# A change to a kernel

A Trainium2 kernel in Tile for eight cores. Each change is traced through the code before it is run; then its result is given, and at the end why.

## The inputs

From the reference program:

~~~python
D_MODEL = 1024
BATCH = 1
SEQ = 256
DEPTH = 1
DA_HEAD_DIM = 128
DA_HEADS = D_MODEL // (2 * DA_HEAD_DIM)
SW_HEAD_DIM = 64
SW_HEADS = D_MODEL // SW_HEAD_DIM
SW_KV_HEADS = SW_HEADS // 8
WINDOW = 128
Q_BLOCK = 128
N_EXPERTS = 32
TOP_K = 4
D_FF = D_MODEL
SWIGLU_LIMIT = 7.0
SWIGLU_ALPHA = 1.702
MOE_BLOCK = 256
LN_EPS = 1e-5
DEEPNORM_ALPHA = (2.0 * DEPTH) ** 0.25
DEEPNORM_BETA = (8.0 * DEPTH) ** -0.25
NEG_INF = -1e30
DA_QK_COLS = DA_HEADS * 2 * DA_HEAD_DIM
DA_V_COLS = DA_HEADS * 2 * DA_HEAD_DIM
SW_Q_COLS = SW_HEADS * SW_HEAD_DIM
SW_KV_COLS = SW_KV_HEADS * SW_HEAD_DIM
D_IN = 2 * DA_QK_COLS + DA_V_COLS + SW_Q_COLS + 2 * SW_KV_COLS + 2 * D_MODEL
kernel_name = 'hybrid_diffattn_swa_moe_deepnorm'
_drawn_inputs = setup_float32
def setup_float32(seed: int = 0) -> dict:
    key = jax.random.key(0)
    ks = jax.random.split(key, 14)
    f32 = jnp.float32
    x = jax.random.normal(ks[0], (BATCH, SEQ, D_MODEL), f32)
    col_scale = jnp.concatenate([
        jnp.ones((2 * DA_QK_COLS,), f32),
        jnp.full((DA_V_COLS,), DEEPNORM_BETA, f32),
        jnp.ones((SW_Q_COLS + SW_KV_COLS,), f32),
        jnp.full((SW_KV_COLS,), DEEPNORM_BETA, f32),
        jnp.ones((2 * D_MODEL,), f32)])
    w_in = jax.random.normal(ks[1], (DEPTH, D_MODEL, D_IN), f32) * (D_MODEL ** -0.5) * col_scale
    w_o = jax.random.normal(ks[2], (DEPTH, D_MODEL, D_MODEL), f32) * (D_MODEL ** -0.5) * DEEPNORM_BETA
    lambda_qk = jax.random.normal(ks[3], (DEPTH, 4, DA_HEAD_DIM), f32) * 0.1
    subln_g = 1.0 + 0.02 * jax.random.normal(ks[4], (DEPTH, 2 * DA_HEAD_DIM), f32)
    sinks = 0.5 * jax.random.normal(ks[5], (DEPTH, SW_HEADS), f32)
    ln_g = 1.0 + 0.02 * jax.random.normal(ks[6], (DEPTH, 2, D_MODEL), f32)
    ln_b = 0.02 * jax.random.normal(ks[7], (DEPTH, 2, D_MODEL), f32)
    w_router = jax.random.normal(ks[8], (DEPTH, D_MODEL, N_EXPERTS), f32) * (D_MODEL ** -0.5)
    b_router = 0.01 * jax.random.normal(ks[9], (DEPTH, N_EXPERTS), f32)
    w_up = jax.random.normal(ks[10], (DEPTH, N_EXPERTS, D_MODEL, 2 * D_FF), f32) * (D_MODEL ** -0.5) * DEEPNORM_BETA
    b_up = 0.01 * jax.random.normal(ks[11], (DEPTH, N_EXPERTS, 2 * D_FF), f32)
    w_down = jax.random.normal(ks[12], (DEPTH, N_EXPERTS, D_FF, D_MODEL), f32) * (D_FF ** -0.5) * DEEPNORM_BETA
    b_down = 0.01 * jax.random.normal(ks[13], (DEPTH, N_EXPERTS, D_MODEL), f32)
    return {'x': x, 'w_in': w_in, 'w_o': w_o, 'lambda_qk': lambda_qk, 'subln_g': subln_g,
            'sinks': sinks, 'ln_g': ln_g, 'ln_b': ln_b, 'w_router': w_router, 'b_router': b_router,
            'w_up': w_up, 'b_up': b_up, 'w_down': w_down, 'b_down': b_down}
def setup_float32(seed=0):
    import zlib
    import numpy as np
    out = dict(_drawn_inputs(seed))
    spreads = {}
    factors = {'subln_g': 22.805, 'sinks': 37.13, 'b_router': 7.803, 'b_up': 26.671, 'b_down': 8.0}
    for name, (base, spread) in spreads.items():
        noise = np.random.default_rng([zlib.crc32(name.encode()), seed]).standard_normal(out[name].shape)
        drawn = base * np.exp(spread * noise) if base else spread * noise
        out[name] = jnp.asarray(drawn.astype(out[name].dtype))
    for name, factor in factors.items():
        out[name] = (out[name] * factor).astype(out[name].dtype)
    return out
def setup_inputs():
    return {k: jnp.asarray(v).astype(jnp.bfloat16) for k, v in setup_float32(0).items()}
~~~

## The kernel

This version passes the check below. Parts that the changes do not touch are left out, as marked.

~~~python
from contextlib import ExitStack
import ml_dtypes
import numpy as np
import concourse.bass as bass
import concourse.tile as tile
from concourse import mybir
from concourse.dve_ops import TENSOR_MUL_SAT
ACTF = mybir.ActivationFunctionType
ALU = mybir.AluOpType
AX = mybir.AxisListType
BF = mybir.dt.bfloat16
F32 = mybir.dt.float32
I32 = mybir.dt.int32
ENG = mybir.EngineType
GROUPS = [list(range(8))]
D = 1024
EPS = 1e-5
ALPHA = 2.0 ** 0.25
NEG = -1e30
CAP = 256
PARTS = ((0, 512), (512, 256), (768, 256))
def input_shard_spec():
    ax = ("core_a", "core_b", "hbm")
    return {
        "w_o": (None, ("core_a", "core_b"), None),
        "w_up": (None, ax, None, None),
        "b_up": (None, ax, None),
        "w_down": (None, ax, None, None),
        "b_down": (None, ax, None),
    }
def _tables():
    p = np.arange(128)
    u = np.arange(32)
    sel1 = (u[None, :] == (2 * (p % 16) + (p // 16) % 2)[:, None]).astype(np.float64)
    sel2 = [(u[None, :] == (2 * (p % 16) + q)[:, None]).astype(np.float64) for q in range(2)]
    e4 = np.zeros((128, 128))
    e4[:4] = (p[None, :] // 32 == np.arange(4)[:, None])
    cb = np.concatenate([sel1, sel2[0], sel2[1], e4], axis=1).astype(ml_dtypes.bfloat16)
    same = ((p[:, None] % 32 == p[None, :] % 32) / 1024.0).astype(np.float32)
    scal = np.zeros((8, 2), np.float32)
    alibi = np.zeros((8, 4, 5, 384), np.float32)
    for c in range(8):
        h, qb = c // 2, c % 2
        scal[c] = (-128.0 * qb, 128.0 - 128.0 * qb)
        slopes = [2.0 ** (-8.0 * (h + 1) / 4)] + [2.0 ** (-8.0 * (4 * h + j + 1) / 16) for j in range(4)]
        for t, s in enumerate(slopes):
            hi = np.float32(np.float32(s).astype(ml_dtypes.bfloat16))
            lo = np.float32(s) - hi
            alibi[c, 0:2, t, 0:128] = p + 128 * qb
            alibi[c, 0, t, 128:] = -hi
            alibi[c, 1, t, 128:] = -lo
            alibi[c, 2, t, 0:128] = hi
            alibi[c, 3, t, 0:128] = lo
            alibi[c, 2:4, t, 128:] = np.arange(256)
    return cb, same, scal, alibi.astype(ml_dtypes.bfloat16)
def kernel(tc: tile.TileContext, ins: dict, outs: list) -> None:
    nc = tc.nc
# ... lines 58 to 64 left out
    with ExitStack() as stack:
# ... lines 66 to 68 left out
        act = sb.tile([128, 8, CAP], BF, name="act")
        yT = sb.tile([128, 8, CAP], BF, name="yT")
        bupt = sb.tile([128, 2 * D], BF, name="bupt")
        bsel = sb.tile([128, 4, CAP], BF, name="bsel")
        c7 = sb.tile([128, 1], F32, name="c7")
        y2 = sb.tile([128, D], BF, name="y2")
        c119 = sb.tile([128, 1], F32, name="c119")
        rcv = sb.tile([128, D], BF, name="rcv")
        hall = sb.tile([128, 2, D], BF, name="hall")
        gsel = sb.tile([128, 8], F32, name="gsel")
        rc = sb.tile([128, 2048], BF, name="rc")
# ... lines 80 to 84 left out
        def bank(i, shape, dtype=F32):
            return ps.tile(shape, dtype, tag=f"b{i}", name=f"b{i}")
        persistent = {"cb", "ident", "strict", "ones", "iota", "same", "mhalf", "wr", "br", "bdn", "x32",
                      "lng", "hb", "hah", "hal", "ahi", "alo"}
        live = {"pool": p1}
        def T(shape, dtype, name):
            pool = sb if name in persistent else live["pool"]
            return pool.tile(shape, dtype, name=name)
        pid_s = nc.sync.partition_id()
# ... lines 94 to 97 left out
        nc.gpsimd.memset(ones[:], 1.0)
        ident = T([128, 128], BF, "ident")
        nc.gpsimd.affine_select(ident[:], ones[:, 0:128], pattern=[[-1, 128]], compare_op=ALU.is_equal, fill=0.0,
                                base=0, channel_multiplier=1)
        ident = ident[:]
        mhalf = T([128, 1], F32, "mhalf")
        nc.vector.memset(mhalf[:], -0.5)
        junk = T([128, 1], F32, "junk")
        nc.scalar.activation(junk[:], mhalf[:], ACTF.Exp)
        dist = p1.tile([128, 256], F32, tag="dist", name="dist")
        nc.gpsimd.iota(dist[:], pattern=[[-1, 256]], base=0, channel_multiplier=1,
                       allow_small_or_imprecise_dtypes=True)
        kpad = T([128, 2, 256], BF, "kpad")
        nc.vector.memset(kpad[:], 0.0)
        nc.vector.memset(c119[:], 7.0 * 1.702)
        nc.vector.memset(c7[:], 7.0)
        nc.vector.memset(bupt[:], 0.0)
        nc.vector.memset(bupt[32:33, 1::2], 1.0)
        onef = T([1, 128], F32, "onef")
        nc.vector.memset(onef[:], 1.0)
        xs = p1.tile([128, 2, D], BF, tag="xs", name="xs")
# ... lines 119 to 125 left out
        lamt = p1.tile([1, 512], BF, tag="lamt", name="lamt")
# ... lines 127 to 131 left out
        seg = {}
        def load_seg(name, base):
            t = T([128, 8, 256], BF, "w_" + name)
            if name == "kv":
                nc.sync.dma_start(out=t[:], in_=wv[:, :, 4096:4352])
            else:
                nc.sync.dma_start(out=t[:], in_=wv[:, :, bass.ds(h_s * 256 + base, 256)])
            seg[name] = t
# ... lines 140 to 157 left out
        nc.sync.dma_start(out=lnr[:, 2:4], in_=ins["ln_b"].rearrange("b i (j f) -> j (b i) f", j=4))
        nc.sync.dma_start(out=bupt[0:4, :], in_=ins["b_up"].rearrange("b e f -> (b e) f"))
        same = T([128, 128], F32, "same")
        wr = T([128, 8, 32], BF, "wr")
        br = T([1, 32], BF, "br")
# ... lines 163 to 175 left out
        wu, wd = [], []
        prev = []
        def stream(dst, src):
            if late and len(prev) % 2 == 1:
                a, b = late.pop(0)
                nc.sync.dma_start(out=a, in_=b)
            d = nc.sync.dma_start(out=dst, in_=src)
            if len(prev) >= 4:
                tc.add_manual_dep(d.ins, prev[-4].ins.name,
                                  mybir.DependencyInfo(mybir.DependencyClass.Sync, mybir.DependencyReason.DATA),
                                  reason="pace")
            prev.append(d)
        uv = ins["w_up"].rearrange("b e (k p) f -> p (b e) k f", p=128)
        dv = ins["w_down"].rearrange("b e (k p) f -> p (b e) k f", p=128)
        def stream_expert(e, pool):
            row = []
            for half in range(2):
                for k in range(4):
                    t = pool.tile([128, 2, D], BF, name=f"wu{half}{k}")
                    for a in range(2):
                        stream(t[:, a], uv[:, e, 2 * k + a, D * half:D * half + D])
                    row.append(t)
            wu.append(row)
            row = []
            for n in range(2):
                for k in range(4):
                    if e == 3 and n == 1:
                        lo = 512 + 256 * (k // 2)
                        t = pool.tile([128, 4, 256], BF, name=f"wd{n}{k}")
                        stream(t[:], dv[:, e, 4 * (k % 2):4 * (k % 2) + 4, lo:lo + 256])
                    else:
                        t = pool.tile([128, 2, 512], BF, name=f"wd{n}{k}")
                        stream(t[:], dv[:, e, 2 * k:2 * k + 2, 512 * n:512 * n + 512])
                    row.append(t)
            wd.append(row)
        stream_expert(0, wp)
        stream_expert(1, wp)
        order = ExitStack()
        order.enter_context(tc.manual_schedule(engines={ENG.PE, ENG.DVE, ENG.Activation}))
# ... lines 215 to 231 left out
        lp = p1.tile([1, 2, 128], F32, tag="lp", name="lp")
# ... lines 233 to 246 left out
        nc.gpsimd.tensor_scalar(sub4[:], subg[:], 0.4, None, op0=ALU.mult)
        def proj(t, lhs, rhs):
            for k in range(8):
                nc.tensor.matmul(t, lhsT=lhs(k), rhs=rhs(k), start=(k == 0), stop=(k == 7))
# ... lines 251 to 253 left out
        kT = p1.tile([128, 2, 256], BF, tag="kT", name="kT")
# ... lines 255 to 275 left out
        pda = p1.tile([128, 2, 256], F32, tag="pda", name="pda")
# ... lines 277 to 293 left out
        sqT = T([128, 2, 128], BF, "sqT")
        nc.scalar.mul(sqT[:, 0], psq[:, 0], 0.125)
        rda = T([128, 2], F32, "rda")
        nc.vector.reciprocal(rda[:], den[:, 0:2])
        nlr = T([128, 1], F32, "nlr")
        nc.vector.tensor_tensor(nlr[:], rda[:, 1:2], nlam[:], op=ALU.mult)
        nc.vector.tensor_scalar(pda[:, 1], pda[:, 1], nlr[:], None, op0=ALU.mult)
        acomb = T([128, 256], BF, "acomb")
        nc.vector.scalar_tensor_tensor(acomb[:], pda[:, 0], rda[:, 0:1], pda[:, 1], op0=ALU.mult, op1=ALU.add)
        nc.vector.tensor_scalar(sqT[:, 1], psq[:, 1], 0.125, None, op0=ALU.mult)
        for c in range(2):
            for a in range(2):
                nc.tensor.matmul(ssw[c][:, a], lhsT=sqT[:, c], rhs=kpad[:, a], start=False, stop=(a == 1))
        pta = bank(1, [128, 2, 128], BF)
        for c in range(2):
            nc.tensor.transpose(pta[:, c], acomb[:, 128 * c:128 * c + 128], ident)
        for c in range(2):
            nc.vector.tensor_reduce(nmx[:, 2 + 2 * c:4 + 2 * c], ssw[c][:], axis=AX.X, op=ALU.max, negate=True)
            nc.vector.tensor_tensor(nmx[:, 2 + 2 * c:4 + 2 * c], nmx[:, 2 + 2 * c:4 + 2 * c], nsink[:, 2 * c:2 * c + 2], op=ALU.min)
        for j in range(4):
            nc.scalar.activation(psw[:, j], ssw[j // 2][:, j % 2], ACTF.Exp, bias=nmx[:, 2 + j:3 + j], accum_out=den[:, 2 + j:3 + j])
        aT = T([128, 2, 128], BF, "aT")
        nc.vector.tensor_copy(aT[:], pta[:])
        es = T([128, 4], F32, "es")
        nc.vector.tensor_tensor(es[:], nmx[:, 2:6], nsink[:], op=ALU.subtract)
        nc.scalar.activation(es[:], es[:], ACTF.Exp)
        strict = T([128, 128], BF, "strict")
        nc.gpsimd.affine_select(strict[:], ones[:, 0:128], pattern=[[1, 128]], compare_op=ALU.is_gt, fill=0.0,
                                base=0, channel_multiplier=-1)
        nc.gpsimd.memset(y2[:], 0.0)
        nc.gpsimd.memset(bsel[:], 0.0)
        nc.gpsimd.affine_select(bsel[0:4], ones[0:4, :].unsqueeze(1).to_broadcast([4, 4, CAP]), pattern=[[-1, 4], [0, CAP]],
                                compare_op=ALU.is_equal, fill=0.0, base=0, channel_multiplier=1)
        nc.gpsimd.memset(bsel[32:33], 1.0)
        for t in (act, yT):
            nc.gpsimd.memset(t[:], 0.0)
        iota = T([128, CAP], BF, "iota")
        nc.gpsimd.iota(iota[:], pattern=[[1, CAP]], base=1, channel_multiplier=0, allow_small_or_imprecise_dtypes=True)
        pv = bank(2, [128, 2, 256])
        for c in range(2):
# ... lines 334 to 342 left out
        for j in range(4):
            for c in range(2):
                nc.tensor.transpose(ptp[:, j, c], psw[:, j, 128 * c:128 * c + 128], ident)
        pT = T([128, 4, 2, 128], BF, "pT")
        nc.vector.tensor_copy(pT[:, 0:2], ptp[:, 0:2])
# ... lines 348 to 351 left out
        sqj = p1.tile([128, 256], F32, tag="lp", name="sqj")
        ssq = T([128, 1], F32, "ssq")
        nc.scalar.activation(sqj[:], oA[:], ACTF.Square, accum_out=ssq[:])
        rr = T([128, 1], F32, "rr")
        nc.vector.tensor_scalar(rr[:], ssq[:], 1.0 / 256, EPS, op0=ALU.mult, op1=ALU.add)
        nc.gpsimd.tensor_tensor(rr[:], rr[:], mhalf[:], op=ALU.pow)
        nc.vector.tensor_tensor(es[:], es[:], den[:, 2:6], op=ALU.add)
        rsw = T([128, 4], F32, "rsw")
        nc.vector.reciprocal(rsw[:], es[:])
# ... lines 361 to 365 left out
        tg = p1.tile([128, 2, 256], F32, tag="xs", name="tg")
        proj(pg[0][:], lambda k: xTo[:, k], lambda k: seg["ga"][:, k])
        nc.scalar.activation(tg[:, 0], pg[0][:], ACTF.Tanh, scale=0.5)
        oBs = p1.tile([128, 4, 64], F32, tag="lamt", name="oBs")
        nc.vector.scalar_tensor_tensor(oBs[:], oB[:], 0.5, rsw[:].unsqueeze(2).to_broadcast([128, 4, 64]), op0=ALU.mult, op1=ALU.mult)
        oAs = T([128, 256], F32, "oAs")
        nc.vector.scalar_tensor_tensor(oAs[:], oA[:], rr[:], sub4[:], op0=ALU.mult, op1=ALU.mult)
        mA = p1.tile([128, 256], F32, tag="dist", name="mA")
        nc.vector.scalar_tensor_tensor(mA[:], tg[:, 0], 1.0, oAs[:], op0=ALU.add, op1=ALU.mult)
        proj(pg[1][:], lambda k: xTo[:, k], lambda k: seg["gb"][:, k])
        nc.scalar.activation(tg[:, 1], pg[1][:], ACTF.Tanh, scale=0.5)
        mB = p1.tile([128, 256], F32, tag="kT", name="mB")
        nc.vector.scalar_tensor_tensor(mB[:], tg[:, 1], 1.0, oBs[:].rearrange("p j f -> p (j f)"), op0=ALU.add, op1=ALU.mult)
        mg = T([128, 256], BF, "mg")
        nc.vector.tensor_tensor(mg[:], mA[:], mB[:], op=ALU.add)
        ptm = bank(1, [128, 2, 128], BF)
        for c in range(2):
            nc.tensor.transpose(ptm[:, c], mg[:, 128 * c:128 * c + 128], ident)
        mgT = T([128, 2, 128], BF, "mgT")
        nc.vector.tensor_copy(mgT[:], ptm[:])
        mixp = p1.tile([128, D], BF, tag="pda", name="mixp")
        for n in range(2):
# ... lines 388 to 390 left out
            if n == 0:
                nc.vector.tensor_copy(mixp[:, 0:512], pm[:])
            else:
                nc.scalar.copy(mixp[:, 512:1024], pm[:])
        inc = cc.remote_dma_broadcast_einops(rcv[:], mixp[:], remote_sem=cc.sems[0], rearrange="R (S t) f -> S (R t) f")
        lng = T([128, 4, 256], BF, "lng")
        for i in range(2):
            pb = bank(2 + i, [128, 512])
            nc.tensor.matmul(pb[:], lhsT=e4, rhs=lnr[:, 2 * i:2 * i + 2, :].rearrange("p a f -> p (a f)"), start=True, stop=True)
            nc.scalar.copy(lng[:, 2 * i:2 * i + 2, :], pb[:].rearrange("p (a f) -> p a f", a=2))
        ahi = T([128, 128], BF, "ahi")
        alo = T([128, 128], BF, "alo")
        a_hi = float(np.float32(np.float32(ALPHA).astype(ml_dtypes.bfloat16)))
        nc.vector.tensor_scalar(ahi[:], ident, a_hi, None, op0=ALU.mult)
        nc.vector.tensor_scalar(alo[:], ident, ALPHA - a_hi, None, op0=ALU.mult)
        p1_stack.close()
        cc.wait_inc(cc.sems[0], inc, acquire=[rcv[:]])
        wp3 = stack.enter_context(tc.sbuf_pool(name="wp3", bufs=1, reuse_waits="tile"))
        p2 = stack.enter_context(tc.sbuf_pool(name="p2", bufs=1, reuse_waits="tile"))
        live["pool"] = p2
        stream_expert(2, wp3)
        P = [bank(4, [128, 512]), bank(5, [128, 512])]
        for t in P:
            nc.vector.memset(t[:], 0.0)
        up = [T([128, 2, CAP], F32, f"up{i}") for i in range(2)]
        sg = [T([128, 2, CAP], F32, f"sg{i}") for i in range(2)]
        def layer_norm(pr, b, i, dst):
            st = T([128, 2], F32, f"st{i}")
            nc.vector.reduce_sum(st[:, 0:1], pr[:], axis=AX.X)
            sq = T([128, 256], BF, f"sq{i}")
            nc.scalar.activation(sq[:], pr[:], ACTF.Square, accum_out=st[:, 1:2])
            pst = bank(b, [128, 2])
            nc.tensor.matmul(pst[:], lhsT=same[:], rhs=st[:], start=True, stop=True)
            mv = T([128, 2], F32, f"mv{i}")
            nc.vector.tensor_copy(mv[:], pst[:])
            var = T([128, 1], F32, f"var{i}")
            nc.vector.tensor_tensor(var[:], mv[:, 0:1], mv[:, 0:1], op=ALU.mult)
            nc.vector.scalar_tensor_tensor(var[:], mv[:, 1:2], EPS, var[:], op0=ALU.add, op1=ALU.subtract)
            rs = T([128, 1], F32, f"rs{i}")
            nc.gpsimd.tensor_tensor(rs[:], var[:], mhalf[:], op=ALU.pow)
            u = p2.tile([128, 256], F32, tag="u", name=f"u{i}")
            nc.vector.scalar_tensor_tensor(u[:], pr[:], mv[:, 0:1], lng[:, i], op0=ALU.subtract, op1=ALU.mult)
            nc.vector.scalar_tensor_tensor(dst, u[:], rs[:], lng[:, 2 + i], op0=ALU.mult, op1=ALU.add)
            return u, rs
        pr1 = bank(0, [128, 256])
        nc.tensor.matmul(pr1[:], lhsT=ahi[:], rhs=x32[:], start=True, stop=False)
        nc.tensor.matmul(pr1[:], lhsT=alo[:], rhs=x32[:], start=False, stop=False)
        for j in range(4):
            nc.tensor.matmul(pr1[32 * j:32 * j + 32, :], lhsT=sel1, rhs=rcv[:, 256 * j:256 * j + 256],
                             start=False, stop=True, tile_position=(0, 32 * j))
        hb = T([128, 256], BF, "hb")
        u0, rs0 = layer_norm(pr1, 1, 0, hb[:])
# ... lines 443 to 446 left out
        for c in range(2):
            nc.tensor.transpose(pth[:, c], hb[:, 128 * c:128 * c + 128], ident)
        hT = T([128, 2, 128], BF, "hT")
        nc.scalar.copy(hT[:], pth[:])
        plg = bank(3, [32, 32])
        nc.tensor.matmul(plg[:], lhsT=ones[0:1, 0:32], rhs=br[:], start=True, stop=False)
        for j in range(4):
            for c in range(2):
                nc.tensor.matmul(plg[:], lhsT=hT[:, c, 32 * j:32 * j + 32], rhs=wr[:, 2 * j + c], start=False, stop=(j == 3 and c == 1))
        t8 = T([32, 8], F32, "t8")
        nc.vector.max(t8[:], plg[:])
        nv0 = T([32, 1], F32, "nv0")
        nc.vector.tensor_scalar(nv0[:], t8[:, 0:1], -1.0, None, op0=ALU.mult)
        eg = T([32, 32], F32, "eg")
        nc.scalar.activation(eg[:], plg[:], ACTF.Exp, bias=nv0[:])
        nc.scalar.activation(nv0[:], eg[:, 0:1], ACTF.Silu)
        nc.vector.memset(t8[:, 4:8], 3.0e38)
        rep = T([32, 32], F32, "rep")
        nc.vector.match_replace(out=rep[:], in_to_replace=t8[:], in_values=plg[:], imm_value=-3.0e38)
        em = T([32, 32], F32, "em")
        dg = T([32, 1], F32, "dg")
        nc.vector.scalar_tensor_tensor(em[:], rep[:], -3.0e38, eg[:], op0=ALU.is_equal, op1=ALU.mult, accum_out=dg[:])
        nc.vector.reciprocal(dg[:], dg[:])
        gt = T([32, 32], F32, "gt")
        nc.vector.tensor_scalar(gt[:], em[:], dg[:], None, op0=ALU.mult)
        ginc = cc.remote_dma_broadcast_einops(gsel[:], gt[:], remote_sem=cc.sems[2], rearrange="R (t q) (S e) -> S (R t) (q e)", sizes={"q": 2, "e": 4})
        hf = T([128, 256], F32, "hf")
        nc.vector.scalar_tensor_tensor(hf[:], u0[:], rs0[:], lng[:, 2], op0=ALU.mult, op1=ALU.add)
        hah = T([128, 256], BF, "hah")
        nc.vector.tensor_scalar(hah[:], hf[:], ALPHA, None, op0=ALU.mult)
        hal = T([128, 256], BF, "hal")
        nc.vector.scalar_tensor_tensor(hal[:], hf[:], ALPHA, hah[:], op0=ALU.mult, op1=ALU.subtract)
        P += [bank(6, [128, 512]), bank(7, [128, 512])]
        for t in P[2:]:
# ... lines 481 to 487 left out
        ppos = bank(1, [128, 8])
        nc.tensor.matmul(ppos[:], lhsT=strict[:], rhs=mk[:], start=True, stop=False)
        nc.tensor.matmul(ppos[:, 4:8], lhsT=ones[:, 0:128], rhs=mk[:, 0:4], start=False, stop=True)
        gsb = T([128, 8], BF, "gsb")
        nc.scalar.copy(gsb[:], gsel[:])
        cnt = T([1, 7], I32, "cnt")
        nc.vector.tensor_scalar(cnt[:, 0:4], pcn[:], 1.0, None, op0=ALU.max)
        nmf = T([1, 2], F32, "nmf")
        nc.vector.tensor_reduce(nmf[:, 0:1], pcn[:], axis=AX.X, op=ALU.max)
        nc.vector.tensor_scalar(cnt[:, 4:5], nmf[:, 0:1], 1.0, None, op0=ALU.max)
        nc.vector.tensor_scalar(nmf[:, 1:2], nmf[:, 0:1], 128.0, 511.0, op0=ALU.is_gt, op1=ALU.mult)
        nc.vector.tensor_scalar(cnt[:, 5:6], nmf[:, 1:2], 1.0, None, op0=ALU.add)
        nc.vector.tensor_scalar(cnt[:, 6:7], nmf[:, 1:2], 1.0, 256.0, op0=ALU.add, op1=ALU.min)
        pm_ = T([128, 8], F32, "pm_")
        nc.vector.scalar_tensor_tensor(pm_[:], ppos[:], 1.0, mk[:], op0=ALU.add, op1=ALU.mult)
        oh = p2.tile([128, 4, 2, CAP], BF, tag="oh", name="oh")
        def one_hot(e):
            for q in range(2):
                nc.vector.tensor_scalar(oh[:, e, q], iota[:], pm_[:, 4 * q + e:4 * q + e + 1], None, op0=ALU.is_equal)
        def shape_reg(eng, i, src, pair=None):
            val = eng.value_load(cnt[0:1, src:src + 1])
            regs = [(eng.shape_register(i), [(1, val)])]
            if pair is not None:
                regs.append((eng.shape_register(pair), [(CAP, 2), (1, val)]))
            fns = []
            for reg, pattern in regs:
                eng.move_shape([reg], [pattern])
                fns.append(lambda ap, reg=reg: ap.shape_from_register(reg))
            return fns if pair is not None else fns[0]
        pe_n = {0: shape_reg(nc.tensor, 0, 0)}
        a_n, a_p = shape_reg(nc.scalar, 0, 4, pair=3)
        one_hot(0)
        one_hot(1)
        v_n, v_p = shape_reg(nc.vector, 0, 4, pair=1)
        cc.wait_inc(cc.sems[1], hinc, acquire=[hall[:]])
        hgs = {}
        bank_turn = [0]
        def next_banks():
            bank_turn[0] ^= 2
            return P[2 - bank_turn[0]:4 - bank_turn[0]]
        def copy_pair(eng, dst, src):
            if eng is nc.vector:
                nc.vector.tensor_copy(v_p(dst), v_p(src))
            else:
                nc.scalar.activation(a_p(dst), a_p(src), ACTF.Copy)
        def gather(e, half):
            if half == 0:
                hgs[e] = p2.tile([128, 8, CAP], BF, tag="hg", name="hg")
            todo = []
            for i, t in enumerate(next_banks()):
                t = t.rearrange("p (a c) -> p a c", a=2)
                k2 = 2 * half + i
                for a in range(2):
                    k = 2 * k2 + a
                    for q in range(2):
                        nc.tensor.matmul(pe_n[e](t[:, a]), lhsT=hall[:, q, 128 * k:128 * k + 128], rhs=pe_n[e](oh[:, e, q]), start=(q == 0), stop=(q == 1))
                todo.append((hgs[e][:, 2 * k2:2 * k2 + 2], t))
            return todo
        for half in range(2):
            t0, t1 = gather(0, half)
            copy_pair(nc.vector, *t0)
            copy_pair(nc.scalar, *t1)
        ohT = T([128, 2, 4, 2, 128], BF, "ohT")
        gslot = T([128, 2, 4], F32, "gslot")
        gT = T([4, 2, 128], BF, "gT")
        def transposes(b):
            pto = bank(3 - b, [128, 4, 2, 128], BF)
            for e in range(4):
                for q in range(2):
                    nc.tensor.transpose(pto[:, e, q], oh[:, e, q, 128 * b:128 * b + 128], ident)
            nc.scalar.copy(ohT[:, b, 0:2], pto[:, 0:2])
            nc.vector.tensor_copy(ohT[:, b, 2:4], pto[:, 2:4])
        def slot_gates():
            pgs = bank(0, [128, 2, 4])
            for b in range(2):
                for e in range(4):
                    for q in range(2):
                        nc.tensor.matmul(pgs[:, b, e:e + 1], lhsT=oh[:, e, q, 128 * b:128 * b + 128], rhs=gsb[:, 4 * q + e:4 * q + e + 1], start=(q == 0), stop=(q == 1))
            nc.vector.tensor_scalar(gslot[:], pgs[:], 1.0 / 1.702, None, op0=ALU.mult)
            ptg = bank(1, [4, 2, 128], BF)
            for q in range(2):
                nc.tensor.transpose(ptg[:, q], gsb[:, 4 * q:4 * q + 4], ident)
            nc.vector.tensor_copy(gT[:], ptg[:])
        comb = [[None, None], [None, None]]
        def comb_bias():
            for q in range(2):
                for n in range(2):
                    comb[q][n] = bank(2 * q + n, [128, 512])
                    nc.tensor.matmul(comb[q][n][:], lhsT=gT[:, q], rhs=bdn[:, 512 * n:512 * n + 512], start=True, stop=False)
        def up_pair(e, i):
            tiles = [t.rearrange("p (a c) -> p a c", a=2) for t in next_banks()]
            for s in range(2):
                for a in range(2):
                    f = 2 * i + a
                    o = pe_n[e](tiles[s][:, a])
                    nc.tensor.matmul(o, lhsT=bupt[:, 256 * f + s:256 * f + 256:2], rhs=pe_n[e](bsel[:, e]), start=True, stop=False)
                    for k in range(8):
                        w = wu[e][4 * (f // 4) + k // 2]
                        nc.tensor.matmul(o, lhsT=w[:, k % 2, 256 * (f % 4) + s:256 * (f % 4) + 256:2], rhs=pe_n[e](hgs[e][:, k]), start=False, stop=(k == 7))
            nc.scalar.activation(a_p(sg[i % 2][:]), a_p(tiles[0]), ACTF.Relu, bias=c7[:], scale=-1.0)
            nc.vector.tensor_scalar(v_p(up[i % 2][:]), v_p(tiles[1]), -6.0, 8.0, op0=ALU.max, op1=ALU.min)
            nc.scalar.activation(a_p(sg[i % 2][:]), a_p(sg[i % 2][:]), ACTF.Silu, bias=c119[:], scale=-1.702)
        def multiply(e, i):
            for a in range(2):
                nc.vector.custom_op(TENSOR_MUL_SAT, out=v_n(act[:, 2 * i + a]), in0=v_n(up[i % 2][:, a]), in1=v_n(sg[i % 2][:, a]),
                                    s0=3.0e38, s1=-3.0e38)
        ys = {}
        def w_down(e, k, lo, w):
            if e < 3 or lo < 512:
                return wd[e][4 * (lo // 512) + k // 2][:, k % 2, lo % 512:lo % 512 + w]
            return wd[3][4 + 2 * ((lo - 512) // 256) + k // 4][:, k % 4]
        def down_proj(e, i, lo, w):
            py = P[i % 2][:, 0:w]
            for k in range(8):
                nc.tensor.matmul(py, lhsT=act[:, k, 0:128], rhs=w_down(e, k, lo, w), start=(k == 0), stop=(k == 7))
            nc.scalar.mul(ys[e][:, lo:lo + w], py, gslot[:, 0, e:e + 1])
        def down_turned(e):
            for half in range(2):
                for i, t in enumerate(next_banks()):
                    t = t.rearrange("p (a c) -> p a c", a=2)
                    c2 = 2 * half + i
                    for a in range(2):
                        for k in range(8):
                            nc.tensor.matmul(pe_n[e](t[:, a]), lhsT=w_down(e, k, 128 * (2 * c2 + a), 128), rhs=pe_n[e](act[:, k]), start=(k == 0), stop=(k == 7))
                    copy_pair((nc.scalar, nc.vector)[i], yT[:, 2 * c2:2 * c2 + 2], t)
        def turn_back(e):
            banks = next_banks()
            for i in range(2):
                for c in range(4):
                    nc.tensor.matmul(banks[i][:, 128 * c:128 * c + 128], lhsT=yT[:, 4 * i + c, 0:128], rhs=ident, start=True, stop=True)
            nc.scalar.mul(ys[e][:, 0:512], banks[0][:], gslot[:, 0, e:e + 1])
            nc.vector.tensor_scalar(ys[e][:, 512:1024], banks[1][:], gslot[:, 0, e:e + 1], None, op0=ALU.mult)
        def down_rest(e, i, lo, w, py=None):
            n, a = (pe_w2, a_w2) if w == 512 else (pe_w3, a_w3)
            py = P[2 + i % 2][:, 0:w] if py is None else py
            for k in range(8):
                nc.tensor.matmul(n(py), lhsT=act[:, k, 128:256], rhs=n(w_down(e, k, lo, w)), start=(k == 0), stop=(k == 7))
            nc.scalar.activation(a(y2[:, lo:lo + w]), a(py), ACTF.Copy, scale=gslot[:, 1, e:e + 1])
        def combine(e, lo, w):
            n = pe_w2 if w == 512 else pe_w3
            for ap, oht, yt in ((lambda t: t, 0, ys[e]), (n, 1, y2)):
                for q in range(2):
                    c = comb[q][lo // 512][:, lo % 512:lo % 512 + w]
                    nc.tensor.matmul(ap(c), lhsT=ohT[:, oht, e, q], rhs=ap(yt[:, lo:lo + w]), start=False,
                                     stop=(e == 3 and oht == 1), skip_group_check=(e == 3 and lo == 768))
        for e in range(4):
            if e == 1:
                stream_expert(3, wp)
            for i in range(4):
                up_pair(e, i)
                if i > 0:
                    multiply(e, i - 1)
                if e == 0:
                    if i == 0:
                        for j in range(2, 4):
                            one_hot(j)
                        a_w2 = shape_reg(nc.scalar, 1, 5)
                        a_w3 = shape_reg(nc.scalar, 2, 6)
                    if i == 1:
                        transposes(0)
                        pe_n[1] = shape_reg(nc.tensor, 1, 1)
                    if i == 2:
                        transposes(1)
                        slot_gates()
                elif i == 0:
                    for lo in (0, 512):
                        combine(e - 1, lo, 512)
                if i == 1:
                    ys[e] = p2.tile([128, D], BF, tag="y", name="y")
            if e == 3:
                multiply(e, 3)
                continue
            t = gather(e + 1, 0)
            copy_pair(nc.vector, *t[0])
            copy_pair(nc.scalar, *t[1])
            multiply(e, 3)
            t = gather(e + 1, 1)
            copy_pair(nc.vector, *t[0])
            copy_pair(nc.scalar, *t[1])
            if e == 0:
                comb_bias()
                pe_w2 = shape_reg(nc.tensor, 4, 5)
                pe_n[2] = shape_reg(nc.tensor, 2, 2)
                pe_n[3] = shape_reg(nc.tensor, 3, 3)
                pe_w3 = shape_reg(nc.tensor, 5, 6)
            down_turned(e)
            for i, py in enumerate(next_banks()):
                down_rest(e, i, 512 * i, 512, py)
            turn_back(e)
        cs = p2.tile([128, 2048], BF, tag="oh", name="cs")
        waits = []
        for i, (lo, w) in enumerate(PARTS):
            down_proj(3, i, lo, w)
            down_rest(3, i, lo, w)
            combine(3, lo, w)
            src = cs[:, 2 * lo:2 * (lo + w)].rearrange("p (q f) -> p q f", q=2)
            nc.vector.tensor_copy(src[:, 0], comb[0][lo // 512][:, lo % 512:lo % 512 + w])
            nc.scalar.copy(src[:, 1], comb[1][lo // 512][:, lo % 512:lo % 512 + w])
            dst = rc[:, 2 * lo:2 * (lo + w)].rearrange("p (q f) -> p q f", q=2)
            inc = cc.remote_dma_broadcast_einops(dst, src, remote_sem=cc.sems[3 + i], rearrange="R (S t) q f -> S (R t) q f")
            waits.append((3 + i, inc, dst))
        order.close()
        for i, inc, dst in waits:
            cc.wait_inc(cc.sems[i], inc, acquire=[dst])
        pr2 = bank(4, [128, 256])
        nc.tensor.matmul(pr2[:], lhsT=ident, rhs=hah[:], start=True, stop=False)
        nc.tensor.matmul(pr2[:], lhsT=ident, rhs=hal[:], start=False, stop=False)
        for j in range(4):
            lo, w = PARTS[max(0, j - 1)]
            for q in range(2):
                part = rc[:, 2 * lo + w * q:2 * lo + w * q + w]
                nc.tensor.matmul(pr2[32 * j:32 * j + 32, :], lhsT=sel2[q], rhs=part[:, 256 * j - lo:256 * j - lo + 256],
                                 start=False, stop=(q == 1), tile_position=(0, 32 * j))
        ob = T([128, 256], BF, "ob")
        layer_norm(pr2, 5, 1, ob[:])
        finc = [cc.remote_dma_broadcast_einops(hall[:, q], ob[q::2, :], remote_sem=cc.sems[6 + q], repeat="R (j t) f -> S (R t) (j f)", sizes={"j": 4}) for q in range(2)]
        ov = out.rearrange("b (q p) d -> p (b q) d", p=128)
        for q in range(2):
            cc.wait_inc(cc.sems[6 + q], finc[q], acquire=[hall[:, q]])
            nc.sync.dma_start(out=ov[:, q], in_=hall[:, q])
~~~

## The check

Each version is built for the chip and then run in the instruction-level simulator with its race detector on. The run must end, and the outputs must be finite and agree with the reference within bounds. A version can fail by a data race, a semaphore race, a deadlock, NaN or inf, wrong values, a read of memory that it has not written, or a refusal by the build. The simulator fills memory that was never written with NaN and refuses most reads of bytes that still belong to an earlier tile. Tile gives a tile its slot at its first write; tiles of one tag take their slots in the order in which the code first writes them, while other ready work may be reordered; a deadlock over slots is found when the kernel is built. The race detector takes semaphore waits and drains, with what follows from them, as order. Queue order serves between TensorE's matmuls and transposes, except in the row-tile case below; on another engine it does not order a compute instruction's write after an earlier compute instruction's read, whatever the distance. It also counts as data races, when nothing orders them, two engines on one PSUM bank and 32-partition quadrant, reads included; two matmuls from different row tiles of one tiling mode into one bank and quadrant; and two Pool instructions in which different Q7 cores both read or both write the same 16 partitions, the cores being counted from each operand's start partition. A wait on an engine's compute instruction covers its earlier compute instructions. Most reads of SBUF or PSUM bytes last written under another tensor's name are refused, padding included.

## Change 1, to the kernel above

~~~diff
--- before.py
+++ after.py
@@ -36,7 +36,7 @@
     e4 = np.zeros((128, 128))
     e4[:4] = (p[None, :] // 32 == np.arange(4)[:, None])
     cb = np.concatenate([sel1, sel2[0], sel2[1], e4], axis=1).astype(ml_dtypes.bfloat16)
-    same = ((p[:, None] % 32 == p[None, :] % 32) / 1024.0).astype(np.float32)
+    same = ((p[:, None] % 32 == p[None, :] % 32) / 4.0).astype(np.float32)
     scal = np.zeros((8, 2), np.float32)
     alibi = np.zeros((8, 4, 5, 384), np.float32)
     for c in range(8):
@@ -415,12 +415,13 @@
         up = [T([128, 2, CAP], F32, f"up{i}") for i in range(2)]
         sg = [T([128, 2, CAP], F32, f"sg{i}") for i in range(2)]
         def layer_norm(pr, b, i, dst):
-            st = T([128, 2], F32, f"st{i}")
-            nc.vector.reduce_sum(st[:, 0:1], pr[:], axis=AX.X)
-            sq = T([128, 256], BF, f"sq{i}")
-            nc.scalar.activation(sq[:], pr[:], ACTF.Square, accum_out=st[:, 1:2])
+            st = T([128, 6], F32, f"st{i}")
+            nc.vector.bn_stats(st[:], pr[:])
+            ag = T([128, 2], F32, f"ag{i}")
+            nc.vector.bn_aggr(ag[:], st[:])
+            nc.vector.scalar_tensor_tensor(ag[:, 1:2], ag[:, 0:1], ag[:, 0:1], ag[:, 1:2], op0=ALU.mult, op1=ALU.add)
             pst = bank(b, [128, 2])
-            nc.tensor.matmul(pst[:], lhsT=same[:], rhs=st[:], start=True, stop=True)
+            nc.tensor.matmul(pst[:], lhsT=same[:], rhs=ag[:], start=True, stop=True)
             mv = T([128, 2], F32, f"mv{i}")
             nc.vector.tensor_copy(mv[:], pst[:])
             var = T([128, 1], F32, f"var{i}")
@@ -574,19 +575,35 @@
                 for n in range(2):
                     comb[q][n] = bank(2 * q + n, [128, 512])
                     nc.tensor.matmul(comb[q][n][:], lhsT=gT[:, q], rhs=bdn[:, 512 * n:512 * n + 512], start=True, stop=False)
+        def up_matmul(e, i, s, a, k, o):
+            f = 2 * i + a
+            if k < 0:
+                nc.tensor.matmul(o, lhsT=bupt[:, 256 * f + s:256 * f + 256:2], rhs=pe_n[e](bsel[:, e]), start=True, stop=False)
+            else:
+                w = wu[e][4 * (f // 4) + k // 2]
+                nc.tensor.matmul(o, lhsT=w[:, k % 2, 256 * (f % 4) + s:256 * (f % 4) + 256:2], rhs=pe_n[e](hgs[e][:, k]), start=False, stop=(k == 7))
+        def gate_and_up(i, tiles):
+            nc.scalar.activation(a_p(sg[i % 2][:]), a_p(tiles[0]), ACTF.Relu, bias=c7[:], scale=-1.0)
+            nc.vector.tensor_scalar(v_p(up[i % 2][:]), v_p(tiles[1]), -6.0, 8.0, op0=ALU.max, op1=ALU.min)
+            nc.scalar.activation(a_p(sg[i % 2][:]), a_p(sg[i % 2][:]), ACTF.Silu, bias=c119[:], scale=-1.702)
         def up_pair(e, i):
             tiles = [t.rearrange("p (a c) -> p a c", a=2) for t in next_banks()]
             for s in range(2):
                 for a in range(2):
-                    f = 2 * i + a
-                    o = pe_n[e](tiles[s][:, a])
-                    nc.tensor.matmul(o, lhsT=bupt[:, 256 * f + s:256 * f + 256:2], rhs=pe_n[e](bsel[:, e]), start=True, stop=False)
-                    for k in range(8):
-                        w = wu[e][4 * (f // 4) + k // 2]
-                        nc.tensor.matmul(o, lhsT=w[:, k % 2, 256 * (f % 4) + s:256 * (f % 4) + 256:2], rhs=pe_n[e](hgs[e][:, k]), start=False, stop=(k == 7))
-            nc.scalar.activation(a_p(sg[i % 2][:]), a_p(tiles[0]), ACTF.Relu, bias=c7[:], scale=-1.0)
-            nc.vector.tensor_scalar(v_p(up[i % 2][:]), v_p(tiles[1]), -6.0, 8.0, op0=ALU.max, op1=ALU.min)
-            nc.scalar.activation(a_p(sg[i % 2][:]), a_p(sg[i % 2][:]), ACTF.Silu, bias=c119[:], scale=-1.702)
+                    for k in range(-1, 8):
+                        up_matmul(e, i, s, a, k, pe_n[e](tiles[s][:, a]))
+            gate_and_up(i, tiles)
+        def up_half(e, half):
+            pairs = [[t.rearrange("p (a c) -> p a c", a=2) for t in next_banks()] for i in range(2)]
+            for k in range(-1, 8):
+                for i in range(2):
+                    for s in range(2):
+                        for a in range(2):
+                            up_matmul(e, 2 * half + i, s, a, k, pe_n[e](pairs[i][s][:, a]))
+            for i in range(2):
+                gate_and_up(2 * half + i, pairs[i])
+                if i == 0 and half > 0:
+                    multiply(e, 2 * half - 1)
         def multiply(e, i):
             for a in range(2):
                 nc.vector.custom_op(TENSOR_MUL_SAT, out=v_n(act[:, 2 * i + a]), in0=v_n(up[i % 2][:, a]), in1=v_n(sg[i % 2][:, a]),
@@ -596,30 +613,28 @@
             if e < 3 or lo < 512:
                 return wd[e][4 * (lo // 512) + k // 2][:, k % 2, lo % 512:lo % 512 + w]
             return wd[3][4 + 2 * ((lo - 512) // 256) + k // 4][:, k % 4]
-        def down_proj(e, i, lo, w):
-            py = P[i % 2][:, 0:w]
-            for k in range(8):
-                nc.tensor.matmul(py, lhsT=act[:, k, 0:128], rhs=w_down(e, k, lo, w), start=(k == 0), stop=(k == 7))
-            nc.scalar.mul(ys[e][:, lo:lo + w], py, gslot[:, 0, e:e + 1])
+        def turned_pair(e, c2, t, eng):
+            t = t.rearrange("p (a c) -> p a c", a=2)
+            for a, k in ([(a, k) for a in range(2) for k in range(8)] if e < 3 else [(a, k) for k in range(8) for a in range(2)]):
+                nc.tensor.matmul(pe_n[e](t[:, a]), lhsT=w_down(e, k, 128 * (2 * c2 + a), 128), rhs=pe_n[e](act[:, k]), start=(k == 0), stop=(k == 7))
+            copy_pair(eng, yT[:, 2 * c2:2 * c2 + 2], t)
         def down_turned(e):
             for half in range(2):
                 for i, t in enumerate(next_banks()):
-                    t = t.rearrange("p (a c) -> p a c", a=2)
-                    c2 = 2 * half + i
-                    for a in range(2):
-                        for k in range(8):
-                            nc.tensor.matmul(pe_n[e](t[:, a]), lhsT=w_down(e, k, 128 * (2 * c2 + a), 128), rhs=pe_n[e](act[:, k]), start=(k == 0), stop=(k == 7))
-                    copy_pair((nc.scalar, nc.vector)[i], yT[:, 2 * c2:2 * c2 + 2], t)
+                    turned_pair(e, 2 * half + i, t, (nc.scalar, nc.vector)[i])
+        def turn_part(e, t, lo, w, eng):
+            for c in range(w // 128):
+                nc.tensor.matmul(t[:, 128 * c:128 * c + 128], lhsT=yT[:, lo // 128 + c, 0:128], rhs=ident, start=True, stop=True)
+            if eng is nc.scalar:
+                nc.scalar.mul(ys[e][:, lo:lo + w], t[:, 0:w], gslot[:, 0, e:e + 1])
+            else:
+                nc.vector.tensor_scalar(ys[e][:, lo:lo + w], t[:, 0:w], gslot[:, 0, e:e + 1], None, op0=ALU.mult)
         def turn_back(e):
-            banks = next_banks()
-            for i in range(2):
-                for c in range(4):
-                    nc.tensor.matmul(banks[i][:, 128 * c:128 * c + 128], lhsT=yT[:, 4 * i + c, 0:128], rhs=ident, start=True, stop=True)
-            nc.scalar.mul(ys[e][:, 0:512], banks[0][:], gslot[:, 0, e:e + 1])
-            nc.vector.tensor_scalar(ys[e][:, 512:1024], banks[1][:], gslot[:, 0, e:e + 1], None, op0=ALU.mult)
-        def down_rest(e, i, lo, w, py=None):
+            for i, t in enumerate(next_banks()):
+                turn_part(e, t, 512 * i, 512, (nc.scalar, nc.vector)[i])
+        def down_rest(e, lo, w, py):
             n, a = (pe_w2, a_w2) if w == 512 else (pe_w3, a_w3)
-            py = P[2 + i % 2][:, 0:w] if py is None else py
+            py = py[:, 0:w]
             for k in range(8):
                 nc.tensor.matmul(n(py), lhsT=act[:, k, 128:256], rhs=n(w_down(e, k, lo, w)), start=(k == 0), stop=(k == 7))
             nc.scalar.activation(a(y2[:, lo:lo + w]), a(py), ACTF.Copy, scale=gslot[:, 1, e:e + 1])
@@ -633,6 +648,16 @@
         for e in range(4):
             if e == 1:
                 stream_expert(3, wp)
+            if e == 3:
+                up_half(e, 0)
+                multiply(e, 0)
+                for lo in (0, 512):
+                    combine(e - 1, lo, 512)
+                up_half(e, 1)
+                multiply(e, 2)
+                multiply(e, 3)
+                ys[e] = p2.tile([128, D], BF, tag="y", name="y")
+                break
             for i in range(4):
                 up_pair(e, i)
                 if i > 0:
@@ -654,9 +679,6 @@
                         combine(e - 1, lo, 512)
                 if i == 1:
                     ys[e] = p2.tile([128, D], BF, tag="y", name="y")
-            if e == 3:
-                multiply(e, 3)
-                continue
             t = gather(e + 1, 0)
             copy_pair(nc.vector, *t[0])
             copy_pair(nc.scalar, *t[1])
@@ -672,13 +694,18 @@
                 pe_w3 = shape_reg(nc.tensor, 5, 6)
             down_turned(e)
             for i, py in enumerate(next_banks()):
-                down_rest(e, i, 512 * i, 512, py)
+                down_rest(e, 512 * i, 512, py)
             turn_back(e)
         cs = p2.tile([128, 2048], BF, tag="oh", name="cs")
         waits = []
         for i, (lo, w) in enumerate(PARTS):
-            down_proj(3, i, lo, w)
-            down_rest(3, i, lo, w)
+            if i == 0:
+                for j in range(2):
+                    turned_pair(3, j, P[j], (nc.scalar, nc.vector)[j])
+            else:
+                turned_pair(3, i + 1, P[i - 1], nc.vector)
+            turn_part(3, P[2 + i % 2], lo, w, (nc.scalar, nc.vector)[i % 2])
+            down_rest(3, lo, w, P[i % 2] if i else P[3])
             combine(3, lo, w)
             src = cs[:, 2 * lo:2 * (lo + w)].rearrange("p (q f) -> p q f", q=2)
             nc.vector.tensor_copy(src[:, 0], comb[0][lo // 512][:, lo % 512:lo % 512 + w])
@@ -686,7 +713,6 @@
             dst = rc[:, 2 * lo:2 * (lo + w)].rearrange("p (q f) -> p q f", q=2)
             inc = cc.remote_dma_broadcast_einops(dst, src, remote_sem=cc.sems[3 + i], rearrange="R (S t) q f -> S (R t) q f")
             waits.append((3 + i, inc, dst))
-        order.close()
         for i, inc, dst in waits:
             cc.wait_inc(cc.sems[i], inc, acquire=[dst])
         pr2 = bank(4, [128, 256])
@@ -705,3 +731,4 @@
         for q in range(2):
             cc.wait_inc(cc.sems[6 + q], finc[q], acquire=[hall[:, q]])
             nc.sync.dma_start(out=ov[:, q], in_=hall[:, q])
+        order.close()
~~~

### Trace

**Step 1. The hunks, in order.**
- `_tables`: `same` is scaled by 1/4 instead of 1/1024.
- `layer_norm`: `st` grows from [128, 2] to [128, 6]. `bn_stats`, `bn_aggr` and one `scalar_tensor_tensor` on a new `ag` [128, 2] replace `reduce_sum` and the Square activation. The matmul's moving operand becomes `ag`.
- New `up_matmul`, `gate_and_up` and `up_half`. `up_half` takes all four banks 4..7 and runs `k` outermost.
- `down_proj` goes. `turned_pair` and `turn_part` come in, with `k` outside `a` when `e` is 3. `down_rest` takes its bank as an argument.
- Expert loop: `e == 3` gets its own branch with two `up_half` calls and a `break`. `ys[3]` (tag "y") is made there.
- Tail over `PARTS`: expert 3 now uses the turned form on P[0..3], through `yT`.
- `order.close()` moves to the end.

**Step 2. Are the statistics still the same numbers?** `pr` is [128, 256]. Each LayerNorm row is held by four partitions p, p+32, p+64 and p+96. `bn_aggr` leaves mean and population variance per partition. The added instruction makes `ag[:, 1:2] = mean*mean + var`, which is the mean of squares over 256 columns. The four partitions times 1/4 give the mean over 1024, as the sum over 1024 columns divided by 1024 did. The line `var = mv[:, 1:2] + EPS - mean^2` therefore still holds. `st` is written whole by `bn_stats` if its output is six values for one 256-element chunk; the Trainium skill does not say. `ag` is written by `bn_aggr` before it is read. The only PSUM input is `pr`, on VectorE, which can read PSUM. The matmul operands are both fp32, as before. Every dependency here is within Tile's tracking. Nothing wrong here on the printed lines.

**Step 3. `up_pair` for experts 0..2.** For each `s`, `a`, the loop `range(-1, 8)` issues the bias matmul with `start=True`, then k = 0..7, with `stop` at 7. That is the old order. The operands `bupt[:, 256 * f + s:256 * f + 256:2]` and the `w` index are unchanged. This part is equivalent.

**Step 4. `up_half(3, 0)`: is the bias kept when two groups share a bank?** `next_banks` has been called 2 times initially and 10 times per expert for e = 0, 1, 2 (4 up, 2 gather, 2 `down_turned`, 1 rest, 1 `turn_back`). The turn is 0, so `pairs[0]` is P[0:2] and `pairs[1]` is P[2:4]. Each tile is [128, 512] fp32, 2048 bytes, one bank. `a = 0` is columns 0..255 and `a = 1` is columns 256..511 of that same bank.
- k = -1, i = 0, s = 0, a = 0: `start=True` writes the bias and sets the bits of the written columns.
- k = -1, i = 0, s = 0, a = 1: `start=True` clears the bits of the whole bank on all quadrants, then writes its own half.
- k = 0, a = 0: `start=False` finds its bits clear and overwrites the bias.

The Trainium skill's PSUM page states exactly this for two groups open in one bank and quadrant. The bias of every `a = 0` chunk of expert 3 is lost. `b_up` is about 0.01 × 26.671 = 0.27 in size, and row 32 of `bupt` also adds 1.0 to the up columns, so the loss is large. A group check may object earlier; `skip_group_check` shows that one exists, but its rule is not printed. This is at least a wrong-values fault.

**Step 5. `gate_and_up` and `multiply` in `up_half`.** Half 0 fills `sg[0]`, `up[0]`, then `sg[1]`, `up[1]`; `multiply(3, 0)` follows. Half 1, i = 0: `gate_and_up(2)` rewrites slot 0, already consumed, then `multiply(3, 1)` reads slot 1. `gate_and_up(3)` then rewrites slot 1. `multiply(3, 2)` and `multiply(3, 3)` close it. All eight chunks of `act` are produced once. The order is sound.

**Step 6. Tail, i = 0.** `turned_pair(3, 0, P[0], ...)` and `turned_pair(3, 1, P[1], ...)` use columns `128 * (2 * c2 + a)` = 0, 128, 256, 384. All are below 512, so `w_down` returns `wd[3][k // 2][:, k % 2, lo:lo + 128]`, a [128, 128] stationary operand. Shapes agree. For `e == 3` the list is `for k in range(8) for a in range(2)`, so k = 0, a = 1 clears the bits of k = 0, a = 0, and k = 1, a = 0 overwrites. One contraction chunk is lost in each even 128-column block: the fault of step 4 again.

**Step 7. Tail, i = 1: what does `w_down` return for the upper columns?** `turned_pair(3, 2, P[0], nc.vector)` calls `w_down(3, 0, 128 * (2 * 2 + 0), 128)`, that is lo = 512, w = 128. The first condition `e < 3 or lo < 512` is false. The line reached is
`return wd[3][4 + 2 * ((lo - 512) // 256) + k // 4][:, k % 4]`.
It selects `wd[3][4]`, a tile allocated in `stream_expert` as `pool.tile([128, 4, 256], BF, ...)` for `e == 3 and n == 1`. Indexing `[:, 0]` gives [128, 256]. Neither `lo` within the 256-block nor `w` is applied.

In the earlier version this branch was reached only from `down_proj` and `down_rest` with w = 256, as `rhs`, where 256 columns are right. Neither `w_down` nor `stream_expert` is altered by the diff.

Here the result is `lhsT`. The output is `pe_n[3](t[:, 0])`, 128 partitions, while the stationary operand has 256 columns per partition. The Trainium skill's TensorE page gives the stationary operand as 128×128, and `lhsT.T @ rhs` would need 256 output partitions. No such matmul exists.

For a = 1, lo = 640 gives the same (640 - 512) // 256 = 0, hence the same whole block. For c2 = 3, lo = 768 and 896 both give `wd[3][6 + k // 4]`, again 256 wide. All 32 matmuls of `turned_pair(3, 2)` and `turned_pair(3, 3)` are malformed, as seen at build time from static shapes.

**Step 8. The remaining tail.** `turn_part` reads `yT[:, lo // 128 + c, 0:128]`: chunks 0..3, then 4..5, then 6..7, each after its `turned_pair`. Banks run P2 and P3 for i = 0; P3 and P1 for i = 1; P2 and P0 for i = 2. Tile tracks their reuse. `ys[3]` is first written after `combine(2)` has read `ys[2]`, so tag "y" closes. `down_rest` still asks w = 512 or 256, and its `rhs` widths agree.

**Step 9. `order.close()` moved.** PE, DVE and ACT keep program order through the final LayerNorm and sends. In printed order the sends precede their waits, and producers precede consumers. No cycle appears.

**Step 10. Weighing.** Two faults stand. The interleaved start flags would give wrong values by the PSUM page's rule. The 256-column `lhsT` from `w_down(3, k, lo >= 512, 128)` is certain on every schedule and is met while the kernel is being built, before any value exists. The forecast is a refusal by the build over the matmul's operand shape. Wrong values, or an objection by the group check, are the alternative should the shape somehow be accepted.

Verdict before the run: the build refuses it (chance of passing: 2 in 100).

### Result

The version was refused by the build.

~~~text
AssertionError: matmul output partition dimension mismatch: expected 256 (lhsT free dimension), but got 128
~~~

## Trying a fix

Step 7: `lhsT` from `w_down` spans 256 columns (expected 256), while `turned_pair` writes 128 partitions; slice by `lo % 256` and `w`. Steps 4 and 6 name a second fault: both column halves of a bank need one shared start, on `a == 0`, and one stop, on `a == 1`.

~~~diff
--- before.py
+++ after.py
@@ -579,8 +579,8 @@
             f = 2 * i + a
             if k < 0:
-                nc.tensor.matmul(o, lhsT=bupt[:, 256 * f + s:256 * f + 256:2], rhs=pe_n[e](bsel[:, e]), start=True, stop=False)
+                nc.tensor.matmul(o, lhsT=bupt[:, 256 * f + s:256 * f + 256:2], rhs=pe_n[e](bsel[:, e]), start=(a == 0), stop=False)
             else:
                 w = wu[e][4 * (f // 4) + k // 2]
-                nc.tensor.matmul(o, lhsT=w[:, k % 2, 256 * (f % 4) + s:256 * (f % 4) + 256:2], rhs=pe_n[e](hgs[e][:, k]), start=False, stop=(k == 7))
+                nc.tensor.matmul(o, lhsT=w[:, k % 2, 256 * (f % 4) + s:256 * (f % 4) + 256:2], rhs=pe_n[e](hgs[e][:, k]), start=False, stop=(k == 7 and a == 1))
         def gate_and_up(i, tiles):
             nc.scalar.activation(a_p(sg[i % 2][:]), a_p(tiles[0]), ACTF.Relu, bias=c7[:], scale=-1.0)
@@ -613,9 +613,9 @@
             if e < 3 or lo < 512:
                 return wd[e][4 * (lo // 512) + k // 2][:, k % 2, lo % 512:lo % 512 + w]
-            return wd[3][4 + 2 * ((lo - 512) // 256) + k // 4][:, k % 4]
+            return wd[3][4 + 2 * ((lo - 512) // 256) + k // 4][:, k % 4, lo % 256:lo % 256 + w]
         def turned_pair(e, c2, t, eng):
             t = t.rearrange("p (a c) -> p a c", a=2)
             for a, k in ([(a, k) for a in range(2) for k in range(8)] if e < 3 else [(a, k) for k in range(8) for a in range(2)]):
-                nc.tensor.matmul(pe_n[e](t[:, a]), lhsT=w_down(e, k, 128 * (2 * c2 + a), 128), rhs=pe_n[e](act[:, k]), start=(k == 0), stop=(k == 7))
+                nc.tensor.matmul(pe_n[e](t[:, a]), lhsT=w_down(e, k, 128 * (2 * c2 + a), 128), rhs=pe_n[e](act[:, k]), start=(k == 0 and a == 0), stop=(k == 7 and a == 1))
             copy_pair(eng, yT[:, 2 * c2:2 * c2 + 2], t)
         def down_turned(e):
~~~

Each turned block now gets its own 128 columns, and the calls with w = 256 still get the whole block. The first matmul of a bank clears its bits; the `a = 1` half then overwrites once and accumulates, in either loop order. The new risk is a group check that wants a start per half, or tracks register-shaped widths differently. The new statistics and the moved `order.close()` may hide another fault. A pass is more likely than not. Chance of passing: 77 in 100.

The patched version passed the check.

The run confirms that the patched version builds and agrees with the reference; it was not run on a chip. The patch cures the fault, adds no order and keeps the `k`-outer loops. The slice and the shared start and stop went in together, so neither is proven alone, and no run showed the flags failing. Of the two flags, the shared start is what keeps the sums on a chip; the stop flag has no effect on trn2's sums, so one shared stop is not needed there. The slice could also have been taken in `turned_pair`.

## Why change 1 failed

A matmul computes `lhsT.T @ rhs`, so the free size of `lhsT` is the partition count of the output; this is the rule in the Trainium skill's "TensorE: Matmul & The Clock Gate". Before the change, expert 3's upper columns were fetched only as `rhs` with `w = 256`, where the whole block was the right width.

On a chip. The build refuses this version, so no program exists and nothing reaches a chip.

The trace in hindsight. The forecast of a refusal was right, and step 7 decided it. It followed `lo = 512` into the branch that ignores `w`, and its count of 32 malformed matmuls holds: two `turned_pair` calls of 16 each.

Step 4's doubt about an earlier group check is not settled by this build: the shape assertion was reported first. The second fault, the interleaved start flags of steps 4 and 6, was never run with the shape mended, so no run showed wrong values. By the PSUM page's zero-region rule it is real. The patched version gives the two column halves of each bank in the up projection and in `turned_pair` one start and one stop, and the check accepted that.

Step 2 left the width of the `bn_stats` output open, and step 9, on the moved `order.close()`, was traced with some lines left out. The patched version keeps both hunks and passed, so neither fails the check.

To carry over. When a helper that returns a weight slice moves from `rhs` to `lhsT`, or is called with a new width, evaluate every branch of it with the new arguments. Compare the resulting free size with the output's partition count where the slice is `lhsT`, and with the output's free size where it is `rhs`, including branches the diff leaves untouched.
